# A change to a kernel

A Trainium2 kernel in Tile. Each change is traced through the code before it is run; then its result is given, and at the end why.

## The inputs

From the reference program:

~~~python
D_MODEL = 1024
BATCH = 1
SEQ = 1024
DEPTH = 1
DEC_BATCH = 1
DEC_SEQ = 256
PAST_LEN = 128
HEAD_DIM = 64
A_HEADS = 4
A_VDIM = 2 * HEAD_DIM
A_WIDTH = A_HEADS * A_VDIM
A_Q_COLS = A_HEADS * 2 * HEAD_DIM
A_K_COLS = A_HEADS * 2 * HEAD_DIM
A_V_COLS = A_HEADS * A_VDIM
B_HEADS = 8
B_KV_HEADS = 2
B_GROUP = B_HEADS // B_KV_HEADS
B_WIDTH = B_HEADS * HEAD_DIM
B_Q_COLS = B_HEADS * HEAD_DIM
B_K_COLS = B_KV_HEADS * HEAD_DIM
B_V_COLS = B_KV_HEADS * HEAD_DIM
MIX_WIDTH = A_WIDTH + B_WIDTH
IN_COLS = A_Q_COLS + A_K_COLS + A_V_COLS + B_Q_COLS + B_K_COLS + B_V_COLS
D_FF = 4 * D_MODEL
PLE_DIM = 256
GRID_W = 64
Q_BLOCK = 128
ROPE_THETA = 10000.0
ROPE_HALF = HEAD_DIM // 2
NORM_EPS = 1e-6
SUBLN_EPS = 1e-5
kernel_name = "hymba_diffattn_axialgqa_encoder"
_drawn_inputs = setup_inputs
def setup_inputs(seed: int = 0) -> dict:
    key = jax.random.key(seed)
    ks = jax.random.split(key, 24)
    f32 = jnp.float32
    def nrm(k, shape, scale):
        return jax.random.normal(k, shape, f32) * scale
    def gain(k, shape):
        return 1.0 + 0.02 * jax.random.normal(k, shape, f32)
    return {
        "x_prompt": nrm(ks[0], (BATCH, SEQ, D_MODEL), 1.0),
        "x_sample": nrm(ks[1], (DEC_BATCH, DEC_SEQ, D_MODEL), 1.0),
        "p_prompt": nrm(ks[2], (DEPTH, BATCH, SEQ, PLE_DIM), 1.0),
        "p_sample": nrm(ks[3], (DEPTH, DEC_BATCH, DEC_SEQ, PLE_DIM), 1.0),
        "w_in": nrm(ks[4], (DEPTH, D_MODEL, IN_COLS), D_MODEL ** -0.5),
        "g_mix": gain(ks[5], (DEPTH, D_MODEL)),
        "lambda_q1": nrm(ks[6], (DEPTH, HEAD_DIM), 0.1),
        "lambda_k1": nrm(ks[7], (DEPTH, HEAD_DIM), 0.1),
        "lambda_q2": nrm(ks[8], (DEPTH, HEAD_DIM), 0.1),
        "lambda_k2": nrm(ks[9], (DEPTH, HEAD_DIM), 0.1),
        "g_subln": gain(ks[10], (DEPTH, A_VDIM)),
        "g_qnorm": gain(ks[11], (DEPTH, HEAD_DIM)),
        "g_knorm": gain(ks[12], (DEPTH, HEAD_DIM)),
        "w_out": nrm(ks[13], (DEPTH, MIX_WIDTH, D_MODEL), MIX_WIDTH ** -0.5),
        "g_mlp": gain(ks[14], (DEPTH, D_MODEL)),
        "w_ff1": nrm(ks[15], (DEPTH, D_MODEL, D_FF), D_MODEL ** -0.5),
        "w_ff2": nrm(ks[16], (DEPTH, D_FF, D_MODEL), D_FF ** -0.5),
        "g_ple": gain(ks[17], (DEPTH, D_MODEL)),
        "w_ple_gate": nrm(ks[18], (DEPTH, D_MODEL, D_MODEL), D_MODEL ** -0.5),
        "w_ple_proj": nrm(ks[19], (DEPTH, PLE_DIM, D_MODEL), PLE_DIM ** -0.5),
        "g_final": gain(ks[20], (D_MODEL,)),
    }
def setup_inputs(seed=0):
    import zlib
    import numpy as np
    out = dict(_drawn_inputs(seed))
    spreads = {}
    factors = {'g_mix': 3.044,
     'lambda_q1': 4.076,
     'lambda_k2': 8.0,
     'g_subln': 4.835,
     'g_qnorm': 8.0,
     'g_knorm': 8.0,
     'g_mlp': 3.561,
     'g_ple': 8.0,
     'g_final': 2.942}
    for name, (base, spread) in spreads.items():
        noise = np.random.default_rng([zlib.crc32(name.encode()), seed]).standard_normal(out[name].shape)
        drawn = base * np.exp(spread * noise) if base else spread * noise
        out[name] = __import__('jax').numpy.asarray(drawn.astype(out[name].dtype))
    for name, factor in factors.items():
        out[name] = (out[name] * factor).astype(out[name].dtype)
    return out
~~~

## The kernel

This version passes the check below. Parts that the changes do not touch are left out, as marked.

~~~python
import collections
import contextlib
import functools
import itertools
from contextlib import ExitStack
import numpy as np
import concourse.bass as bass
import concourse.tile as tile
from concourse import mybir
from concourse.masks import make_identity
from concourse._compat import with_exitstack
F32 = mybir.dt.float32
F32R = mybir.dt.float32r
F16 = mybir.dt.float16
AF = mybir.ActivationFunctionType
ALU = mybir.AluOpType
AX = mybir.AxisListType
PSUM = bass.MemoryType.PSUM
DRAM = bass.MemoryType.DRAM
P = 128
D = 1024
KD = D // P
NP_TOK = 1024
NS_TOK = 256
T = NP_TOK + NS_TOK
NT = T // P
DFF = 4096
PLE = 256
SEGS = ((0, NP_TOK), (NP_TOK, NS_TOK))
TCH = ((0, 512), (512, 512), (1024, 256))
DISTW = 1920
DIST0 = 896
LAM_INIT = 0.2
SLOPES = [2.0 ** (-2.0 * (h + 1)) for h in range(4)]
def f(ap):
    return ap.bitcast(F32)
@with_exitstack
def encoder_kernel(ctx: ExitStack, tc: tile.TileContext, x, xT, pT, w_in, w_out, w_ff1, w_ff2, w_gate, w_proj,
                   g_mix, g_mlp, g_ple, g_subln, g_final, g_qn, g_kn, lams, rope, dist, y):
    nc = tc.nc
    pp2 = []
    LEAD = {4: 2000., 5: 2000., 6: 2000.}
    PRE = 14000
    Y = (2,0,0)
    QM = 0
    AW = (-7, -6, -5, -4)
    BW = (-6, -4)
    AVD = 2
    PHB = 4
    PLB = 4
    PB = 6
    QTB = 3
    WPB = 3
    OWV = ()
    TLAG = 1
    W1B = 7
    HNX = (1, 4)
    TRP = 4
    FIRST = ((1, 6), (6, 6), (7, 6), (5, 8))
    NBX = (1,)
    HCP = 3
    W1S = 3
    NBB = 6
    NTB = 2
    QB = 6
    W2B = 3
    W2R = 3
    ARB = 6
    AOB = 3
    LDA = 2
    LC = 500.0
    RATIO = 0.43
    V, S, G, PE = nc.vector, nc.scalar, nc.gpsimd, nc.tensor
    ON_POOL = (0,)
    dma = nc.sync.dma_start
    chain = []
    def load(*args):
        with tc.issue_after(chain[-1].ins) if chain else contextlib.nullcontext():
            chain[:] = [dma(*args)]
        return chain[0]
    def pool(name, bufs=1, side=None, space=None, stack=None):
        kw = dict(name=name, bufs=bufs, reuse_waits="tile")
        if side:
            kw["side"] = side
        if space:
            kw["space"] = space
        return (stack or ctx).enter_context(tc.tile_pool(**kw))
    cp = pool("const", side="left")
    dp = ctx.enter_context(tc.tile_pool(name="dram", bufs=1, space=DRAM))
    qd = [dp.tile([2, P, T], F32, name=f"qd{i}") for i in range(8)]
    kd = [dp.tile([2, P, T], F32, name=f"kd{i}") for i in range(5)]
    vad = [dp.tile([T, 2, P], F32, name=f"vad{i}") for i in range(4)]
    vbd = [dp.tile([T, P], F32, name=f"vbd{i}") for i in range(2)]
    md = [dp.tile([P, 4, 2, T], F32, name=f"md{i}") for i in range(2)]
    MD = {ch: md[ch // 2 % 2][:, ch % 2 + ch // 4 * 2] for ch in range(8)}
    nc.scalar.preload_act_table_set("natural_log_exp_and_others")
    ident = cp.tile([P, P], F32, name="ident")
    make_identity(nc, ident)
    mean_m = cp.tile([P, P], F32, name="mean_m")
    V.memset(mean_m, 1.0 / P)
    def col(name, src, n):
        t = cp.tile([P, n], F32, name=name)
        load(t, src)
        return t
    gmix = cp.tile([P, KD], F32, name="gmix")
    neglam = cp.tile([P, 1], F32, name="neglam")
    def rsqrt(dst, src, scale, eps, tp, n, tag):
        vv = tp.tile([P, n], F32, tag=f"{tag}v", name=f"{tag}v")
        uu = tp.tile([P, n], F32, tag=f"{tag}u", name=f"{tag}u")
        V.tensor_scalar(vv, src, scale, eps, op0=ALU.mult, op1=ALU.add)
        S.activation(uu, vv, AF.Ln)
        S.activation(dst, uu, AF.Exp, scale=-0.5)
        if n == 1:
            S.activation(uu, dst, AF.Copy, scale=-0.5)
            V.scalar_tensor_tensor(vv, dst, dst, vv, op0=ALU.mult, op1=ALU.mult)
            V.scalar_tensor_tensor(dst, vv, -3.0, uu, op0=ALU.add, op1=ALU.mult)
            return
        V.tensor_tensor(uu, dst, dst, op=ALU.mult)
        V.tensor_tensor(uu, uu, vv, op=ALU.mult)
        V.tensor_scalar(uu, uu, -0.5, 1.5, op0=ALU.mult, op1=ALU.add)
        V.tensor_tensor(dst, dst, uu, op=ALU.mult)
    rstd1 = cp.tile([P, NT], F32, name="rstd1")
    def split3(ps, pairs, start=True, stop=True):
        n = len(pairs)
        for i, (a, b) in enumerate(pairs):
            PE.matmul(ps, a, b, start=start and i == 0, stop=stop and i == n - 1)
    w_dma = []
    WHB = 10
    RAWB = 6
    def load_w(src, cols, n, rawp, wp, tag, lo_eng, between={}, dma=dma):
# ... lines 131 to 134 left out
        for kk in range(KD // kn):
            if kk in between:
                between[kk]()
            raw = rawp.tile([P, kn, n], F32, tag="raw", name=f"raw{tag}", bufs=RAWB if n == 256 else 2)
            w_dma[:] = [dma(raw, src[kk * kn * P:(kk + 1) * kn * P, c0:c0 + n].rearrange("(k p) c -> p k c", p=P))]
            a = wp.tile([P, kn, n], F32R, tag="wh", name=f"wh{tag}", **kw)
            b = wp.tile([P, kn, n], F32R, tag="wl", name=f"wl{tag}", **kw)
# ... lines 142 to 151 left out
    xh = xp.tile([P, KD, T], F32R, name="xh")
    xl = xp.tile([P, KD, T], F32R, name="xl")
    R = xp.tile([P, T], F32, name="R")
# ... lines 155 to 158 left out
    def pj(name):
        return ppj.tile([P, 512], F32, tag="pj", name=name)
# ... lines 161 to 176 left out
    def drain(gen):
        for _ in gen:
            pass
    def mm_gen(ps, pairs, step=6):
        n = len(pairs)
        for i, (a, b) in enumerate(pairs):
            PE.matmul(ps, a, b, start=i == 0, stop=i == n - 1)
            if i % step == step - 1:
                yield step * ps.free_size() * 0.422
        if n % step:
            yield (n % step) * ps.free_size() * 0.422
    def load_x(t0, n, ks=KD, k1=0, kn=4, dma=dma, tag="xr"):
        for k0 in range(k1, k1 + ks, kn):
            xr = bp.tile([P, kn, n], F32, tag=tag, name="xr", bufs=2)
            dma(xr, xT[k0 * P:(k0 + kn) * P, t0:t0 + n].rearrange("(k p) t -> p k t", p=P))
            if t0 == k0 == 0:
                load(gmix, g_mix)
            for k in range(k0, k0 + kn):
                S.activation(xh[:, k, t0:t0 + n], xr[:, k - k0], AF.Copy, scale=gmix[:, k:k + 1])
                V.scalar_tensor_tensor(xl[:, k, t0:t0 + n], xr[:, k - k0], gmix[:, k:k + 1], f(xh[:, k, t0:t0 + n]),
                                       op0=ALU.mult, op1=ALU.subtract)
    def stats_x(t0, n, dma=dma):
        for t in range(t0 // P, (t0 + n) // P):
            xt = bp.tile([P, D], F32, tag="xt", name="xt", bufs=2)
            dma(xt, x[t * P:(t + 1) * P, :])
            S.activation(xt, xt, AF.Square, accum_out=ss1[:, t:t + 1])
        t0, t1 = t0 // P, (t0 + n) // P
        rsqrt(rstd1[:, t0:t1], ss1[:, t0:t1], 1.0 / D, 1e-6, bp, t1 - t0, "r1")
    def tok_pairs(w, t):
        wh, wl = w
        c = slice(t * P, (t + 1) * P)
        pr = []
        for k in range(KD):
            pr += [(xh[:, k, c], wh[k]), (xh[:, k, c], wl[k]), (xl[:, k, c], wh[k])]
        return pr
    ss1 = bp.tile([P, NT], F32, name="ss1", bufs=1)
    cs = bp.tile([P, 2, NT, 64], F32, name="cs", bufs=1)
    rc, rs = cs[:, 0], cs[:, 1]
    gq = bp.tile([P, 64], F32, name="gq", bufs=1)
    gk = bp.tile([P, 64], F32, name="gk", bufs=1)
    def norm_rope(ps, t, nh, g):
        r1 = rstd1[:, t:t + 1]
        sq = bp.tile([P, 4, 64], F32, tag="sq", name="sq")
        zg = bp.tile([P, 4, 64], F32, tag="zg", name="zg")
# ... lines 221 to 224 left out
        ss = bp.tile([P, 4], F32, tag="ss", name="ss")
        V.tensor_reduce(out=ss[:, :nh], in_=sq[:, :nh], axis=AX.X, op=ALU.add)
        rr = bp.tile([P, 4], F32, tag="rr", name="rr")
        rsqrt(rr[:, :nh], ss[:, :nh], 1.0 / 64, 1e-6, bp, nh, f"rq{nh}")
        a = bp.tile([P, 4, 64], F32, tag="ra", name="ra")
        b = bp.tile([P, 4, 64], F32, tag="rb", name="rb")
# ... lines 231 to 238 left out
        o = bp.tile([P, 4, 64], F32, tag="ro", name="ro", bufs=3)
        V.tensor_tensor(o[:, :nh], a[:, :nh], rr[:, :nh, None].to_broadcast([P, nh, 64]), op=ALU.mult)
        return o.rearrange("p h d -> p (h d)")
    def b_unit(u, w, hook=None):
# ... lines 243 to 246 left out
        def finish(c0, cn, trp):
            for m in range(npair):
                hl = (bp.tile([P, 2, 512], F32R, tag="qkl", name="qkl", bufs=1) if kv
                      else bp.tile([P, 2, 512], F32R, tag="xr", name="qkl", bufs=2))
                S.activation(hl[:, 0, :cn], trp[m][:, :cn], AF.Copy)
                V.tensor_tensor(hl[:, 1, :cn], trp[m][:, :cn], f(hl[:, 0, :cn]), op=ALU.subtract)
                dst = kd[4] if kv else qd[4 + 2 * u + m]
                dma(dst[:, :, c0:c0 + cn].rearrange("v p t -> p v t"), f(hl[:, :, :cn]))
        def tr(args):
            o, t, c0, cn, trp = args
            for m in range(npair):
                PE.transpose(trp[m][:, t * P - c0:t * P - c0 + P], o[:, m * P:(m + 1) * P], ident)
            if (t + 1) * P == c0 + cn:
                finish(c0, cn, trp)
        for (c0, cn) in TCH:
            trp = None
            for t in range(c0 // P, (c0 + cn) // P):
# ... lines 264 to 266 left out
                ps = pss.pop(t, None) or pp1.tile([P, 512], F32, tag=tag, name="psb", bufs=2)
                if kv and t == 0:
                    pss[1] = pp1.tile([P, 512], F32, tag="pb", name="psb", bufs=2)
# ... lines 270 to 275 left out
                if kv:
                    hl = bp.tile([P, 2, 2, 64], F32R, tag="vbl", name="vbl")
# ... lines 278 to 284 left out
                if trp is None:
                    trp = [pp1.tile([P, 512], F32, tag=f"tr{m}", name="trb", bufs=2) for m in range(npair)]
# ... lines 287 to 290 left out
    def va_unit(u, w):
        for t in range(NT):
            ps = pj("psv")
            yield from mm_gen(ps[:, :256], tok_pairs(w, t))
            hl = bp.tile([P, 2, 2, P], F32R, tag="vl", name="vl")
            v3 = ps[:, :256].rearrange("p (h d) -> p h d", d=P)
            r1 = rstd1[:, t:t + 1]
            S.activation(hl[:, :, 0, :], v3, AF.Copy, scale=r1)
            V.scalar_tensor_tensor(hl[:, :, 1, :], v3, r1, f(hl[:, :, 0, :]), op0=ALU.mult, op1=ALU.subtract)
            for j in range(2):
                dma(vad[2 * u + j][t * P:(t + 1) * P], f(hl[:, j]))
    def qk_unit(dst, scale, w):
        wh, wl = w
        for (c0, cn) in TCH:
# ... lines 305 to 309 left out
            hl = zp.tile([P, 2, 512], F32R, tag="zl", name="zl")
            z = f(hl[:, 1, :cn])
            V.scalar_tensor_tensor(z, ps[:, :cn], scale, R[:, c0:c0 + cn], op0=ALU.mult, op1=ALU.mult)
            S.activation(hl[:, 0, :cn], z, AF.Copy)
            G.tensor_tensor(hl[:, 1, :cn], z, f(hl[:, 0, :cn]), op=ALU.subtract)
            dma(dst[:, :, c0:c0 + cn].rearrange("v p t -> p v t"), f(hl[:, :, :cn]))
    def qk_a(h):
        for c, dst, sc in ((512 + P * h, kd[h], 1.0), (P * h, qd[h], -0.125 / SLOPES[h])):
            w = load_w(w_in, c, P, rawp, wp, "a", G, dma=load)
            yield from qk_unit(dst, sc, w)
    def wload(c, between={}, dma=dma):
        return load_w(w_in, c, 256, bp, bp, "p", V, between, dma)
    first_x = functools.partial(load_x, 0, 256, dma=load)
    w_kv = wload(2048, {1: lambda: first_x(4, 0, 2), 2: lambda: first_x(4, 4, tag="xt")}, load)
    w_va0 = wload(1024, dma=load)
    stats_x(0, 256, load)
    load_x(256, 256, dma=load)
    load(gk, g_kn.to_broadcast([P, 64]))
    load(cs.rearrange("p a t d -> p (a t d)"), rope)
    stats_x(256, 256, load)
    load(gq, g_qn.to_broadcast([P, 64]))
    S.activation(gq, gq, AF.Copy, scale=0.125)
    def hook(t):
        if t in (0, 2, 4):
            load_x(512 + P * t, 256, dma=load)
            stats_x(512 + P * t, 256, load)
    gens = [b_unit(2, w_kv, hook), va_unit(0, w_va0)]
    for n in range(NT // 2):
        for g in gens:
            for _ in itertools.islice(g, 4 if n == 0 and g is gens[0] else 8):
                pass
    for g in gens:
        drain(g)
    gple = col("gple", g_ple, KD)
    gsub = col("gsub", g_subln, 1)
    S.activation(gsub, gsub, AF.Copy, scale=1.0 - LAM_INIT)
    lam_t = bp.tile([P, 4, 64], F32, name="lam_t", bufs=1)
    load(lam_t.rearrange("p a b -> p (a b)"), lams.to_broadcast([P, 256]))
    lam_p = bp.tile([P, 2, 64], F32, name="lam_p", bufs=1)
    V.tensor_tensor(lam_p, lam_t[:, 0::2, :], lam_t[:, 1::2, :], op=ALU.mult)
    lam_e = bp.tile([P, 2], F32, name="lam_e", bufs=1)
    V.tensor_reduce(out=lam_e, in_=lam_p, axis=AX.X, op=ALU.add)
    S.activation(lam_e, lam_e, AF.Exp)
    V.tensor_tensor(neglam, lam_e[:, 1:2], lam_e[:, 0:1], op=ALU.subtract)
    V.tensor_scalar(neglam, neglam, -LAM_INIT, None, op0=ALU.add)
    ones = bp.tile([P, P], F32, name="ones", bufs=1)
    V.memset(ones, 1.0)
    for (c0, cn) in TCH:
        ps = pj("psr")
        for t in range(c0 // P, (c0 + cn) // P):
            dg = bp.tile([P, P], F32, tag="dg", name="dg")
            V.tensor_scalar(dg, ident, rstd1[:, t:t + 1], None, op0=ALU.mult)
            PE.matmul(ps[:, t * P - c0:t * P - c0 + P], ones, dg, start=True, stop=True)
        S.activation(R[:, c0:c0 + cn], ps[:, :cn], AF.Copy)
    weave(b_unit(0, wload(1536, dma=load)), va_unit(1, wload(1280, dma=load)), 1.0)
    weave(b_unit(1, wload(1792, dma=load)), qk_a(0), 1.0)
    bs.close()
    ats = ExitStack()
    ap = pool("ap", side="left", bufs=1, stack=ats)
    pp = pool("pp", space=PSUM, bufs=1, stack=ats)
    TILES = {
        "mm": ([P, 2], F32, 4), "ll": ([P, 2], F32, 4), "rl": ([P, 2], F32, 4), "rla": ([P, 2], F32, 4),
        "o": ([P, 256], F32, 3), "osq": ([P, 256], F32, 1), "or": ([P, 256], F32, 1), "pad": ([P, 16], F32, 1),
        "kt": ([P, T], F32R, 3), f"vt{P}": ([P, NT, P], F32R, 1), "ph": ([P, 2, 256], F32R, PHB), "pl": ([P, 2, 256], F32R, PLB),
        "qt": ([P, 2, 2, 256], F32R, QTB), "p": ([P, 1024], F32, PB), "dist": ([P, DISTW], F16, 1),
# ... lines 375 to 377 left out
    MT = 0
    def tl(tag):
        shape, dt, bufs = TILES[tag]
        return ap.tile(shape, dt, tag=tag, name=tag, bufs=bufs)
# ... lines 382 to 384 left out
    def flush():
        todo, deferred[:] = deferred[:], []
        for fn in todo:
            fn()
    def load_k(i, c):
        kt = tl("kt")
        for v in range(2):
            dma(f(kt[v * 64:(v + 1) * 64, :]), kd[i][v, c * 64:(c + 1) * 64, :])
        return kt
    def load_v(src):
        n = src.shape[1]
        vt = tl(f"vt{n}")
        dma(f(vt[:]), src.rearrange("(j p) e -> p j e", p=P))
        return vt
    def load_q(i, t0):
        qt = tl("qt")
        for dup in range(2):
            if QM:
                dma(f(qt[dup * 64:(dup + 1) * 64]), qd[i][:, :, t0:t0 + 256].rearrange("v (c d) t -> d c v t", d=64))
                continue
            for c in range(2):
                dma(f(qt[dup * 64:(dup + 1) * 64, c]),
                    qd[i][:, c * 64:(c + 1) * 64, t0:t0 + 256].rearrange("v d t -> d v t"))
        return qt
# ... lines 409 to 413 left out
    PH = {n: i for i, n in enumerate(("ld", "tr", "mx", "hi", "ex", "cb", "st", "lo", "qk", "fill", "av", "fin"))}
    def at(r, ph, fn):
        rounds[r].append((PH[ph], len(rounds[r]), fn))
    def mixed_out(r, ch, t0, get):
        st = {}
        def hi():
            st["hl"] = tl("ml")
            S.activation(st["hl"][:, 0], get(), AF.Copy)
        def lo():
            hl = st["hl"]
            G.tensor_tensor(hl[:, 1], get(), f(hl[:, 0]), op=ALU.subtract)
            dma(MD[ch][:, :, t0:t0 + 256], f(hl[:]))
            md_done[ch, t0] = True
        at(r, "fin", hi)
        at(r + 1, "fin", lo)
    def plan_unit(kind, idx, t0, c, b, shared):
# ... lines 430 to 440 left out
        def start():
            if is_a:
                if ("A", idx) not in kv:
                    kv["A", idx] = [load_k(idx, i) for i in range(2)]
                st["k"] = kv["A", idx]
            else:
                j = (idx - 4) // 2
                if ("B", j) not in kv:
                    kv["B", j] = load_k(4, j)
                st["k"] = kv["B", j]
            if c == 0:
                shared["q"] = load_q(idx, t0)
        def values():
            n = ("A", idx) if is_a else ("B", (idx - 4) // 2)
            if n not in vals:
                vals[n] = load_v(vad[idx].rearrange("t v d -> t (v d)") if is_a else vbd[n[1]])
            st["v"] = vals[n]
        at(when[0] - 3, "ld", start)
        at(when[0], "st", values)
        def qk(i, cc):
            ps = pp.tile([P, 1024], F32, tag="sc", name="sc", bufs=2)
            kt = st["k"][cc] if is_a else st["k"]
            for v in range(2):
                for h0 in range(0, sn, 512):
                    n = min(512, sn)
                    PE.matmul(ps[:, h0:h0 + n], shared["q"][:, cc, v, i * P:(i + 1) * P],
                              kt[:, s0 + h0:s0 + h0 + n], start=v == 0, stop=v == 1)
            st["ps", i, cc] = ps
            return sn * 0.844
# ... lines 470 to 482 left out
        def ex(i, cc):
            p = st["p"][i, cc]
            if is_a:
                S.activation(p[:, :sn], p[:, :sn], AF.Exp, scale=-1.0, bias=st["m", i][:, cc:cc + 1],
                             accum_out=st["l", i][:, cc:cc + 1])
            else:
                S.activation(p[:, :sn], st["ps", i, cc][:, :sn], AF.Exp, scale=1.0, bias=st["m", i][:, 0:1],
                             accum_out=st["l", i][:, 0:1])
# ... lines 491 to 514 left out
        def tr(j2):
            t = pp.tile([P, 2, 256], F32, tag="tr", name="tr", bufs=2)
            for jj in range(2):
                j = 2 * j2 + jj
                for i in range(2):
                    PE.transpose(t[:, jj, i * P:(i + 1) * P], st["ws"][i][:, j * P:(j + 1) * P], ident)
            st["tr", j2] = t
            return 436.0
        def hi(j2):
            ph = tl("ph")
            S.activation(ph, st["tr", j2], AF.Copy)
            st["ph", j2] = ph
        def lo(j2):
            pl = tl("pl")
            V.tensor_tensor(pl, st["tr", j2], f(st["ph", j2][:]), op=ALU.subtract)
            st["pl", j2] = pl
        def av(j2):
            if j2 == 0:
                st["av"] = pj("av")
            ph, pl, vt = st["ph", j2], st["pl", j2], st["v"]
            js = [(s0 // P + 2 * j2 + jj, jj) for jj in range(2)]
            pr = [(vt[:, j, 0:P], ph[:, jj]) for j, jj in js]
            if is_a:
                pr += [(vt[:, j, P:2 * P], ph[:, jj]) for j, jj in js]
            pr += [(vt[:, j, 0:P], pl[:, jj]) for j, jj in js]
            for n, (x_, y_) in enumerate(pr):
                PE.matmul(st["av"][:, :256], x_, y_, start=j2 == 0 and n == 0, stop=j2 == nj - 1 and n == len(pr) - 1)
            return 109.0 * len(pr)
# ... lines 543 to 548 left out
        if is_a:
            def f1():
                o = st["o"] = tl("o")
                sq = st["sq"] = tl("osq")
                S.activation(sq, st["av"][:, :256], AF.Square)
                for i in range(2):
                    w = slice(i * P, i * P + P)
                    V.scalar_tensor_tensor(sq[:, w], ident, st["r", i][:, 1:2], sq[:, w], op0=ALU.mult, op1=ALU.add)
                S.activation(o, st["av"][:, :256], AF.Copy, scale=gsub)
            def f2():
                st["ms"] = pp.tile([P, 2, 256], F32, tag="tr", name="ms", bufs=2)[:, 0] if MT else st["av"][:, 256:]
                PE.matmul(st["ms"], mean_m, st["sq"], start=True, stop=True)
                return 430.0
            def f3():
                r = st["or"] = tl("or")
                vv = st["vv"] = tl("snv")
                uu = st["uu"] = tl("snu")
                S.activation(uu, st["ms"], AF.Ln)
                S.activation(vv, st["ms"], AF.Copy)
                S.activation(r, uu, AF.Exp, scale=-0.5)
            def f4():
                r, uu, vv, o = st["or"], st["uu"], st["vv"], st["o"]
                G.tensor_tensor(uu, r, r, op=ALU.mult)
                G.tensor_tensor(uu, uu, vv, op=ALU.mult)
                G.tensor_scalar(uu, uu, -0.5, 1.5, op0=ALU.mult, op1=ALU.add)
                G.tensor_tensor(r, r, uu, op=ALU.mult)
                G.tensor_tensor(o, o, r, op=ALU.mult)
# ... lines 576 to 581 left out
            def f1():
                if c == 0:
                    shared["mx"] = tl("o")
                x_, y_ = slice(c * 64, c * 64 + 64), slice(64 - c * 64, P - c * 64)
                tm = tl("osq")
                S.activation(tm[x_], st["av"][y_, :256], AF.Copy)
                V.tensor_tensor(shared["mx"][x_], st["av"][x_, :256], tm[x_], op=ALU.add)
# ... lines 589 to 604 left out
    def qk_dma(n):
        raws = []
        for kk in range(2):
            raw = rawp.tile([P, 4, P], F32, tag="raw", name="rawq", bufs=2)
            c0 = qk_items[n][1]
            dma(raw, w_in[kk * 512:(kk + 1) * 512, c0:c0 + P].rearrange("(k p) c -> p k c", p=P))
            raws.append(raw)
        return raws
    def qk_split(raws):
        wh, wl = [], []
        for raw in raws:
            a = wp.tile([P, 4, P], F32R, tag="wh", name="whq")
            b = wp.tile([P, 4, P], F32R, tag="wl", name="wlq")
            S.activation(a, raw, AF.Copy)
            G.tensor_tensor(b, raw, f(a[:]), op=ALU.subtract)
            wh += [a[:, i] for i in range(4)]
            wl += [b[:, i] for i in range(4)]
        return wh, wl
    qk_done = []
    def qk_rest():
        w = qk_split(qk_dma(0))
        for n, (h, col, dst, sc) in enumerate(qk_items):
# ... lines 627 to 629 left out
            for ci, (c0, cn) in enumerate(TCH):
# ... lines 631 to 635 left out
                def evac(ps=ps, c0=c0, cn=cn, dst=dst, sc=sc, eng=V if LV and not more and ci == 2 else G):
                    hl = zp.tile([P, 2, 512], F32R, tag="zl", name="zl")
                    z = f(hl[:, 1, :cn])
                    V.scalar_tensor_tensor(z, ps[:, :cn], sc, R[:, c0:c0 + cn], op0=ALU.mult, op1=ALU.mult)
                    S.activation(hl[:, 0, :cn], z, AF.Copy)
                    eng.tensor_tensor(hl[:, 1, :cn], z, f(hl[:, 0, :cn]), op=ALU.subtract)
                    dma(dst[:, :, c0:c0 + cn].rearrange("v p t -> p v t"), f(hl[:, :, :cn]))
                deferred.append(evac)
                yield 0.0
                if ci == 0 and more:
                    w = qk_split(raws)
            qk_done.append(n)
    op_state = {}
    slot_pool = {}
    def slot(tag, shape, dt, name):
        return slot_pool[tag].tile(shape, dt, tag=tag, name=name, bufs=1)
    def open_slots(pool_, tags):
        for tag in tags:
            slot_pool[tag] = pool_
            size = {"H": 2560, "L": 2560, "W": 1024, "Q": 1280, "T": 512}[tag[0]]
            slot(tag, [P, size], F32, tag)
    def open_out_proj():
        xs.close()
        fr = pool("fr", side="right")
        open_slots(fr, [f"H{i}" for i in range(7)] + [f"W{i}" for i in range(9)])
        op_state["h"] = [slot(f"H{j}", [P, 2560], F32, "h_sb") for j in range(NT // 2)]
    TORD = (0, 1, 2, 3, 8, 9, 4, 5, 6, 7)
    def h_row(t):
        j, half = divmod(TORD.index(t), 2)
        return op_state["h"][j][:, half * D:half * D + D]
    RO = 1
    LV = 0
    raw_n = itertools.count()
    ow_n = itertools.count()
    mt_n = itertools.count()
    def opw_dma(ch):
        n = next(raw_n) % 2
        raws = [op_state["h"][2 * n + i + RO][:, 2 * D:] for i in range(2)]
        for i in range(2):
            dma(raws[i], w_out[ch * P:(ch + 1) * P, i * 512:i * 512 + 512])
        return raws
    def opw_split(raws):
        n = next(ow_n) % 5
        if n < 2:
            w = slot(f"H{5 + n}", [P, 2, D], F32R, "ow")
            a, b = w[:, 0], w[:, 1]
        else:
            a, b = (slot(f"W{2 * n - 4 + i}", [P, D], F32R, "ow")[:] for i in range(2))
        for i, raw in enumerate(raws):
            c = slice(i * 512, i * 512 + 512)
            S.activation(a[:, c], raw, AF.Copy)
            G.tensor_tensor(b[:, c], raw, f(a[:, c]), op=ALU.subtract)
        return a, b
    def out_proj(chs, ws, ahead, banks, first):
        raws = []
        for n, ch in enumerate(chs):
            if n >= len(ws):
                raws.append(opw_dma(ch))
                if len(raws) == 2:
                    for _ in range(Y[0]):
                        yield 0.0
# ... lines 697 to 702 left out
        for it, t in enumerate(TORD):
            while any((ch, t // 2 * 256) not in md_done for ch in chs):
                yield 0.0
            mt = slot(f"W{6 + next(mt_n) % 2}", [P, 4, 2, P], F32R, "mt")
            d = dma(f(mt[:]), md[0 if first else 1][:, :, :, t * P:(t + 1) * P])
            if first:
                with tc.issue_after(d.ins):
                    for t_ in TORD[it + 2 if it else 0:it + 3]:
                        dma(h_row(t_), x[t_ * P:(t_ + 1) * P])
            if it == 0:
                for _ in range(Y[2]):
                    yield 0.0
            for n0 in range(0, D, 512):
                ps = banks[nb % len(banks)]("pso")
                nb += 1
                pr = []
                for i in range(4):
                    mh, ml = (mt[:, i, v, :] for v in range(2))
                    a, b = (w[:, n0:n0 + 512] for w in ws[i])
                    pr += [(mh, a), (mh, b), (ml, a)]
                yield from mm_gen(ps, pr, 3)
                def evac(ps=ps, t=t, n0=n0):
                    h = h_row(t)[:, n0:n0 + 512]
                    V.tensor_tensor(h, ps, h, op=ALU.add)
                deferred.append(evac)
                yield 0.0
            if not first:
                op_done.append(t)
            if ahead and it in (2, 5):
                ahead.pop(0)()
    w_next = []
    op_done = []
    def side_work():
        yield from qk_rest()
        flush()
        open_out_proj()
        chs2 = (2, 3, 6, 7)
        ahead = []
        for ch in chs2[:2]:
            box = []
            ahead.append(lambda ch=ch: w_next.append(opw_split(opw_dma(ch))))
        yield from out_proj((0, 1, 4, 5), [], ahead, [pj], True)
        yield from out_proj(chs2, w_next, None, banks2, False)
# ... lines 746 to 755 left out
    for r in range(min(rounds), last + 1):
        cost = 0.0
        todo = sorted(rounds[r], key=lambda q: q[:2])
        for ph, _, fn in todo:
            if ph < PH["fill"]:
                cost += fn() or 0.0
        flush()
        lead = sum((fn_ph == PH["av"]) * LC for fn_ph, _, _ in todo)
        owed += max((cost + lead) * (RATIO if r > 6 else 0.0), LEAD.get(r, 0.0))
        while owed > 0:
            d = next(side, None)
            if not d:
                owed = 0.0
# ... lines 769 to 775 left out
    HT = T // 2
    HP = NT // 2
    HC = HCP * P
    HS = (slice(0, HC), slice(HC, HT))
    pp2.append(pool("pp2", space=PSUM, bufs=1))
    bank = lambda tag, name: pj(name) if tag == "pj" else pp2[0].tile([P, 512], F32, tag=tag, name=name, bufs=2)
    banks2.append(lambda name: bank("f2", name))
    fl = pool("fl", side="left")
    open_slots(fl, [f"L{i}" for i in range(1, 8)] + ["W9", "T2"])
    HSLOT = {1: 0, 6: 1, 7: 2, 5: 3, 4: 5, 2: 6, 3: 4}
    LO = {i: slot(f"L{i}", [P, 4, HT], F32R, f"nlo{i}") for i in range(1, 8)}
    HI = {}
    nts = ExitStack()
    ntp = pool("ntp", side="left", stack=nts)
    gbc = [f(LO[i][:, :, HT - P:]) for i in (2, 3)]
    gd = dp.tile([1, D], F32, name="gd")
    dma(gd, g_mlp)
    for i in range(2):
        dma(gbc[i], gd[:, i * 512:i * 512 + 512].to_broadcast([P, 512]).rearrange("p (k t) -> p k t", t=P))
    hd = [dp.tile([P, HP, D], F32, name=f"hd{i}") for i in range(2)]
    NP1 = DFF // 256
    NB = NP1 // 2
    ad = {i: [dp.tile([2, P, HT], F32, name=f"ad{i}_{b}") for b in range(NB)] for i in range(1, 8)}
    hn = {}
    w1_n = itertools.count()
    def w1_load(p, kh):
        raw = slot(("W8", "W9", "W10")[next(w1_n) % 3], [P, 4, 256], F32, "w1r")
        dma(raw, w_ff1[kh * 512:kh * 512 + 512, p * 256:(p + 1) * 256].rearrange("(k p) c -> p k c", p=P))
        w1raw.setdefault(p, []).append(raw)
    def mlp_norm(t):
        j, half = divmod(TORD.index(t), 2)
        h = h_row(t)
        dma(hd[half][:, j], h)
        pos = 2 * j + half
        hn[t] = (slot("W3", [P, D], F32, "hn") if pos in HNX else
                 ntp.tile([P, D], F32, tag="hn", name="hn", bufs=2))
        ss = ntp.tile([P, 1], F32, tag="nss", name="nss", bufs=2)
        S.activation(hn[t], h, AF.Square, accum_out=ss)
        rs = ntp.tile([P, 1], F32, tag="nrs", name="nrs", bufs=2)
        rsqrt(rs, ss, 1.0 / D, 1e-6, ntp, 1, f"n{half}")
        for i in range(2):
            c = slice(i * 512, i * 512 + 512)
            V.scalar_tensor_tensor(hn[t][:, c].rearrange("p (k t) -> p k t", t=P),
                                   h[:, c].rearrange("p (k t) -> p k t", t=P), rs, gbc[i], op0=ALU.mult, op1=ALU.mult)
    quarter = {}
    def mlp_transpose(pos):
        j, half = divmod(pos, 2)
        src = hn.pop(TORD[pos])
        for kh in range(2):
            tr = pp2[0].tile([P, 4, P], F32, tag="f1" if pos % 2 and pos < TRP else "tr", name="trn", bufs=2)
            for k in range(4):
                PE.transpose(tr[:, k], src[:, (kh * 4 + k) * P:(kh * 4 + k + 1) * P], ident)
            if j in NBX and kh == 0:
                if half == 0:
                    quarter[j] = slot("W2", [P, 2, 4, P], F32, "nb")
                b = quarter[j][:, half]
            else:
                b = ntp.tile([P, 4, P], F32, tag="nb", name="nb", bufs=NBB)
            quarter[j, kh, half] = b
            S.activation(b, tr, AF.Copy)
            yield 436.0
        if half and j < HP - 1:
            for i, b in mlp_sums(j):
                if j >= DIRECT.get(i, HP):
                    n_split(i, slice(j * P, (j + 1) * P), V, b)
                else:
                    G.dma_start(f(LO[i][:, :, j * P:(j + 1) * P]), b)
    DIRECT = {1: 1, 6: 2, 7: 3, 4: 3, 5: 3}
    def mlp_sums(j):
        b11, b21, b12, b22 = (quarter.pop((j, kh, half)) for half in range(2) for kh in range(2))
        def sum_(x, y, op, n):
            if n < 2 or j == HP - 1:
                b = ntp.tile([P, 4, P], F32, tag="nt", name="nt", bufs=NTB)
            else:
                b = op_state["h"][n + 1][:, 2 * D:].rearrange("p (k t) -> p k t", t=P)
            V.tensor_tensor(b, x, y, op=op)
            return b
# ... lines 853 to 861 left out
    def transposes():
        for pos in range(NT):
            yield from mlp_transpose(pos)
    O1 = (1, 6, 7, 5, 4, 2, 3)
    WSLOT = dict(zip(O1, (3, 6, 7, 0, 1, 4, 5)))
    WN = {}
    def w1_ops(p):
        r0, r1 = w1raw.pop(p)
        a11, a12, a21, a22 = r0[:, :, 0:P], r1[:, :, 0:P], r0[:, :, P:], r1[:, :, P:]
        ws = WN[p] = {}
        GS = G if p else V
        def split(i, src, eng=V):
            hl = slot(f"W{WSLOT[i]}", [P, 2, 4, P], F32R, "w1")
            h, l = ws[i] = hl[:, 0], hl[:, 1]
            S.activation(h, src, AF.Copy)
            eng.tensor_tensor(l, src, f(h), op=ALU.subtract)
        split(1, a11)
        t = slot("W2", [P, 2, 4, P], F32, "w1s")
        s3, s2 = t[:, 0], t[:, 1]
        GS.tensor_tensor(s3, a11, a21, op=ALU.subtract)
        GS.tensor_tensor(s2, a22, s3, op=ALU.subtract)
        yield
        split(6, s2)
        yield
        s4 = slot("T2", [P, 4, P], F32, "w1s")
        GS.tensor_tensor(s4, a12, s2, op=ALU.subtract)
        split(7, s3)
        yield
        s1 = slot("W2", [P, 4, P], F32, "w1s")
        GS.tensor_tensor(s1, a21, a22, op=ALU.add)
        split(5, s1)
        yield
        split(4, a22, GS)
        yield
        split(2, a12, GS)
        yield
        split(3, s4)
        if 0 < p < NP1 - 1:
            w1_load(p + 1, 1)
            if p + 2 < NP1:
                w1_load(p + 2, 0)
        yield
    def n_split(i, c, lo_eng, src=None):
        if src is None:
            src = f(LO[i][:, :, c])
        if i not in HI:
            HI[i] = slot(f"H{HSLOT[i]}", [P, 4, HT], F32R, f"nhi{i}")
        S.activation(HI[i][:, :, c], src, AF.Copy)
        lo_eng.tensor_tensor(LO[i][:, :, c], src, f(HI[i][:, :, c]), op=ALU.subtract)
    trs, steps, normed = transposes(), 0, 0
    w1raw = {}
    def first(i):
        n_split(i, slice(0, min(HC, DIRECT.get(i, HP) * P)), V)
    ahead = [(4 * HCP + 1, 6, lambda: next(ops0))] + [(4 * HCP + 1, n, lambda i=i: first(i)) for i, n in FIRST]
    for n, c in enumerate(side):
        flush()
        if n == 0:
            w1_load(0, 0)
            w1_load(0, 1)
            ops0 = w1_ops(0)
        while normed < len(op_done):
            mlp_norm(op_done[normed])
            normed += 1
        if c and n % 2 and steps < 2 * (len(op_done) - TLAG):
            next(trs)
            steps += 1
        if ahead and ahead[0][0] <= steps and ahead[0][1] <= normed:
            ahead.pop(0)[2]()
    flush()
    while normed < len(op_done):
        mlp_norm(op_done[normed])
        normed += 1
    drain(trs)
    for _, _, fn in ahead:
        fn()
    slots = itertools.cycle(("f1", "pj", "f2", "tr"))
    q_n = itertools.count()
    class Unit1:
        qs = {}
        def __init__(self, p, halves):
            self.p, self.halves = p, halves
            self.q = self.qs.setdefault(p, {})
        def put(self, i):
            tag = next(slots)
            wh, wl = WN[self.p][i]
            pss = []
# ... lines 948 to 959 left out
            def q(n):
                if n not in self.q:
                    t = slot(f"Q{next(q_n) % 3}", [P, 2, HT], F32, "q")
                    for x, m in enumerate((1, 6) if n in (1, 6) else (7, 5)):
                        self.q[m] = t[:, x]
                return self.q[n][:, c]
            def out(n, fi, th):
                if fi == th:
                    V.scalar_tensor_tensor(q(n), q(n), 0.0, q(n), op0=ALU.max, op1=ALU.mult)
                else:
                    S.activation(q(n), q(n), AF.Relu)
                    S.activation(q(n), q(n), AF.Square)
                if h == 1 and n != 6:
                    keep(n, self.q[n])
            def keep(n, t):
                dma(ad[{1: 1, 7: 2, 5: 4}.get(n, n)][self.p // 2][self.p % 2], t)
# ... lines 976 to 997 left out
            def keep(i, t):
                dma(ad[i][self.p // 2][self.p % 2], t)
# ... lines 1000 to 1025 left out
    NM = NB * len(O2)
    OPS = {}
    AR, WR, acc = {}, {}, {}
    AOS, WOS, ARS, WRS = ("H0", "H2", "H3"), ("H1", "L7", "L5"), ("L1", "L6"), ("W8", "W9", "Q0", "Q1", "Q2", "Q3")
    WSRC = {1: ((0, 0),), 7: ((1, 1), (0, 1)), 6: ((1, 0),), 4: (), 5: ((0, 1), (0, 0)), 3: ((1, 1),), 2: ((1, 0),)}
    KTS = ("W3", "W6", "W7", "W0", "W1", "W4", "W5", "W2")
# ... lines 1032 to 1067 left out
    hq = {}
    def h_of(j, half, n):
        return hq[half, n][:, j]
    def load_h(half, n, tag):
        t = hq[half, n] = slot(tag, [P, HP, 512], F32, "hq")
        dma(t, hd[half][:, :, n * 512:n * 512 + 512])
    BANKS = ("f2 pj f1 f2 tr", "pj tr f1 f2 pj", "f2 tr f1 pj tr", "f2 pj f1 f2 tr", "tr pj f1 f2 pj",
# ... lines 1075 to 1092 left out
        def add(e, d, x):
            e.tensor_tensor(d, d, x, op=ALU.add)
# ... lines 1095 to 1131 left out
    FORD = [TORD[2 * j + h] for h in (1, 0) for j in range(HP)]
    gw, pw, n3 = [], [], {}
    g_n = itertools.count()
    def w_raw(src):
        n = next(g_n)
        t = slot("W10" if n < 4 else f"W{8 + n % 2}", [P, D], F32, "graw")
        dma(t, src)
        return t
    def gate_w(k, tags):
        raw = w_raw(w_gate[k * P:(k + 1) * P, :])
        if len(tags) == 1:
            t = slot(tags[0], [P, 2, D], F32R, "gw")
            a, b = t[:, 0], t[:, 1]
        else:
            a, b = (slot(t, [P, D], F32R, "gw")[:] for t in tags)
        S.activation(a, raw, AF.Copy, scale=gple[:, k:k + 1])
        V.scalar_tensor_tensor(b, raw, gple[:, k:k + 1], f(a), op0=ALU.mult, op1=ALU.subtract)
        gw.append((a, b))
    def proj_w(k, tag):
        raw = w_raw(w_proj[k * P:(k + 1) * P, :])
        t = slot(tag, [P, 2, D], F32R, "pw")
        S.activation(t[:, 0], raw, AF.Copy)
        V.tensor_tensor(t[:, 1], raw, f(t[:, 0]), op=ALU.subtract)
        pw.append((t[:, 0], t[:, 1]))
    gi_n = itertools.count()
    def h_half(t, n):
        j, half = divmod(TORD.index(t), 2)
        return h_of(j, half, n)
    def gate_input(t):
        n3_ = slot(("H5", "L4")[next(gi_n) % 2], [P, 2, KD, P], F32R, "n3")
        n3h, n3l = n3_[:, 0], n3_[:, 1]
        for n in range(2):
            tr = pp2[0].tile([P, 4, P], F32, tag="tr", name="trg", bufs=2)
# ... lines 1165 to 1168 left out
        ss = gq_.tile([P, 2], F32, tag="gss", name="gss")
        for n in range(2):
            jk = gq_.tile([P, 512], F32, tag="yt", name="gjk", bufs=4)
            S.activation(jk, h_half(t, n), AF.Square, accum_out=ss[:, n:n + 1])
        V.tensor_tensor(ss[:, 0:1], ss[:, 0:1], ss[:, 1:2], op=ALU.add)
        rn = gq_.tile([P, 1], F32, tag="grn", name="grn")
        rsqrt(rn, ss[:, 0:1], 1.0 / D, 1e-6, gq_, 1, "grs")
        S.activation(rn, rn, AF.Copy, scale=-1.0)
        return n3h, n3l, rn
    QUADS = {2: (0, 0, "H6"), 3: (0, 1, "L2"), 4: (1, 0, "H4"), 5: (1, 1, "L3")}
# ... lines 1179 to 1201 left out
    for ti, t in enumerate(FORD):
# ... lines 1203 to 1206 left out
        pr_ = gq_.tile([P, 2, P], F32, tag="pr", name="pr")
        dma(pr_, pT[:, t * P:(t + 1) * P].rearrange("(k p) t -> p k t", p=P))
        p_h = gq_.tile([P, 2, P], F32R, tag="p_h", name="p_h")
        p_l = gq_.tile([P, 2, P], F32R, tag="p_l", name="p_l")
# ... lines 1211 to 1213 left out
        ss = gq_.tile([P, 3], F32, tag="fss", name="fss")
# ... lines 1215 to 1218 left out
        def gate(i):
# ... lines 1220 to 1226 left out
            e = gq_.tile([P, 512], F32, tag="ge", name="ge", bufs=3)[:, :nn]
            d = gq_.tile([P, 512], F32, tag="gd", name="gd")[:, :nn]
# ... lines 1229 to 1235 left out
        def embed(i):
            n0, nn = pieces[i]
            n = slice(n0, n0 + nn)
            pq = banks[1][i][:, :nn]
            pr = []
            for k in range(2):
                pr += [(p_h[:, k], pw[k][0][:, n]), (p_h[:, k], pw[k][1][:, n]), (p_l[:, k], pw[k][0][:, n])]
            split3(pq, pr)
            return pq
        def add(i, e, pq):
            n0, nn = pieces[i]
            n = slice(n0, n0 + nn)
            V.tensor_tensor(e, pq, e, op=ALU.mult)
            h = h_half(t, n0 // 512)[:, n0 % 512:n0 % 512 + nn]
            (V if last else G).tensor_tensor(h, h, e, op=ALU.subtract)
            S.activation(e, h, AF.Square, accum_out=ss[:, i:i + 1])
# ... lines 1252 to 1263 left out
        rf = gq_.tile([P, 1], F32, tag="rf", name="rf")
        rsqrt(rf, ss[:, 0:1], 1.0 / D, 1e-6, gq_, 1, "rf")
        for n0 in range(0, D, 512):
            n = slice(n0, n0 + 512)
            yt = gq_.tile([P, 512], F32, tag="yt", name="yt", bufs=4)
            V.scalar_tensor_tensor(yt, h_half(t, n0 // 512), rf, gfin[:, n], op0=ALU.mult, op1=ALU.mult)
            dma(y[t * P:(t + 1) * P, n], yt)
def _rope_tables():
    def angles(s):
        rows = s // 64
        r = np.repeat(np.arange(rows), 64).astype(np.float32)
        c = np.tile(np.arange(64), rows).astype(np.float32)
        fr = np.float32(10000.0) ** (-np.arange(0, 32, 2).astype(np.float32) / np.float32(32))
        fr = fr.astype(np.float32)
        return r[:, None] * fr, c[:, None] * fr
    cs, sn = [], []
    for s in (NP_TOK, NS_TOK):
        ar, ac = angles(s)
        cs.append(np.concatenate([np.cos(ar), np.cos(ar), np.cos(ac), np.cos(ac)], 1))
        sn.append(np.concatenate([-np.sin(ar), np.sin(ar), -np.sin(ac), np.sin(ac)], 1))
    return np.concatenate(cs).astype(np.float32), np.concatenate(sn).astype(np.float32)
def kernel(x_prompt, x_sample, p_prompt, p_sample, w_in, g_mix, lambda_q1, lambda_k1, lambda_q2, lambda_k2, g_subln,
           g_qnorm, g_knorm, w_out, g_mlp, w_ff1, w_ff2, g_ple, w_ple_gate, w_ple_proj, g_final):
    import concourse.bacc as _bacc
    from concourse.bass_utils import run_bass_kernel_spmd as _run
    c = np.ascontiguousarray
    x = np.concatenate([np.asarray(x_prompt)[0], np.asarray(x_sample)[0]])
    pe = np.concatenate([np.asarray(p_prompt)[0, 0], np.asarray(p_sample)[0, 0]])
    rope = c(np.stack(_rope_tables()).reshape(2, NT, P, 64).transpose(2, 0, 1, 3).reshape(P, -1))
    dist = np.abs(np.arange(P)[:, None] - (np.arange(DISTW)[None, :] - DIST0)).astype(np.float16)
    arrays = {
        "x": c(x), "xT": c(x.T), "pT": c(pe.T),
        "w_in": c(np.asarray(w_in)[0]), "w_out": c(np.asarray(w_out)[0]),
        "w_ff1": c(np.asarray(w_ff1)[0]), "w_ff2": c(np.asarray(w_ff2)[0]),
        "w_gate": c(np.asarray(w_ple_gate)[0]), "w_proj": c(np.asarray(w_ple_proj)[0]),
        "g_mix": c(np.asarray(g_mix)[0].reshape(KD, P).T), "g_mlp": c(np.asarray(g_mlp)[0].reshape(1, D)),
        "g_ple": c(np.asarray(g_ple)[0].reshape(KD, P).T), "g_subln": c(np.asarray(g_subln)[0].reshape(P, 1)),
        "g_final": c(np.asarray(g_final).reshape(1, D)),
        "g_qn": c(np.asarray(g_qnorm)[0].reshape(1, 64)), "g_kn": c(np.asarray(g_knorm)[0].reshape(1, 64)),
        "lams": c(np.concatenate([np.asarray(a)[0] for a in (lambda_q1, lambda_k1, lambda_q2, lambda_k2)])
                  .reshape(1, 256)),
        "rope": rope, "dist": dist,
    }
    nc = _bacc.Bacc("TRN2", target_bir_lowering=False, num_devices=1)
    args = [nc.dram_tensor(f"in_{n}", a.shape, mybir.dt.from_np(a.dtype), kind="ExternalInput").ap()
            for n, a in arrays.items()]
    yo = nc.dram_tensor("y", (T, D), F32, kind="ExternalOutput").ap()
    with tile.TileContext(nc, schedule_with_timeline_sim=True) as tc:
        encoder_kernel(tc, *args, yo)
    r = _run(nc, [{f"in_{n}": a for n, a in arrays.items()}], core_ids=[0])
    out = np.asarray(r.results[0]["y"])
    return out[None, :NP_TOK], out[None, NP_TOK:]
~~~

## The check

Each version is built for the chip and then run in the instruction-level simulator with its race detector on. The run must end, and the outputs must be finite and agree with the reference within bounds. A version can fail by a data race, a semaphore race, a deadlock, NaN or inf, wrong values, a read of memory that it has not written, or a refusal by the build. The simulator fills memory that was never written with NaN and refuses most reads of bytes that still belong to an earlier tile. Tile gives a tile its slot at its first write; tiles of one tag take their slots in the order in which the code first writes them, while other ready work may be reordered; a deadlock over slots is found when the kernel is built. The race detector takes semaphore waits and drains, with what follows from them, as order. Queue order serves between TensorE's matmuls and transposes, except in the row-tile case below; on another engine it does not order a compute instruction's write after an earlier compute instruction's read, whatever the distance. It also counts as data races, when nothing orders them, two engines on one PSUM bank and 32-partition quadrant, reads included; two matmuls from different row tiles of one tiling mode into one bank and quadrant; and two Pool instructions in which different Q7 cores both read or both write the same 16 partitions, the cores being counted from each operand's start partition. A wait on an engine's compute instruction covers its earlier compute instructions. Most reads of SBUF or PSUM bytes last written under another tensor's name are refused, padding included.

## Change 1, to the kernel above

~~~diff
--- before.py
+++ after.py
@@ -41,7 +41,7 @@
     pp2 = []
     LEAD = {4: 2000., 5: 2000., 6: 2000.}
     PRE = 14000
-    Y = (2,0,0)
+    Y = (2,0,2)
     QM = 0
     AW = (-7, -6, -5, -4)
     BW = (-6, -4)
@@ -103,6 +103,9 @@
         load(t, src)
         return t
     gmix = cp.tile([P, KD], F32, name="gmix")
+    gmlp = cp.tile([P, KD], F32, name="gmlp")
+    eps6 = cp.tile([P, 1], F32, name="eps6")
+    V.memset(eps6, 1e-6)
     neglam = cp.tile([P, 1], F32, name="neglam")
     def rsqrt(dst, src, scale, eps, tp, n, tag):
         vv = tp.tile([P, n], F32, tag=f"{tag}v", name=f"{tag}v")
@@ -341,6 +344,7 @@
     for g in gens:
         drain(g)
     gple = col("gple", g_ple, KD)
+    load(gmlp, g_mlp)
     gsub = col("gsub", g_subln, 1)
     S.activation(gsub, gsub, AF.Copy, scale=1.0 - LAM_INIT)
     lam_t = bp.tile([P, 4, 64], F32, name="lam_t", bufs=1)
@@ -667,7 +671,6 @@
     LV = 0
     raw_n = itertools.count()
     ow_n = itertools.count()
-    mt_n = itertools.count()
     def opw_dma(ch):
         n = next(raw_n) % 2
         raws = [op_state["h"][2 * n + i + RO][:, 2 * D:] for i in range(2)]
@@ -703,7 +706,7 @@
         for it, t in enumerate(TORD):
             while any((ch, t // 2 * 256) not in md_done for ch in chs):
                 yield 0.0
-            mt = slot(f"W{6 + next(mt_n) % 2}", [P, 4, 2, P], F32R, "mt")
+            mt = slot(("W6", "W7", "W8")[it % 3 if first or it < 6 else it % 2], [P, 4, 2, P], F32R, "mt")
             d = dma(f(mt[:]), md[0 if first else 1][:, :, :, t * P:(t + 1) * P])
             if first:
                 with tc.issue_after(d.ins):
@@ -787,11 +790,6 @@
     HI = {}
     nts = ExitStack()
     ntp = pool("ntp", side="left", stack=nts)
-    gbc = [f(LO[i][:, :, HT - P:]) for i in (2, 3)]
-    gd = dp.tile([1, D], F32, name="gd")
-    dma(gd, g_mlp)
-    for i in range(2):
-        dma(gbc[i], gd[:, i * 512:i * 512 + 512].to_broadcast([P, 512]).rearrange("p (k t) -> p k t", t=P))
     hd = [dp.tile([P, HP, D], F32, name=f"hd{i}") for i in range(2)]
     NP1 = DFF // 256
     NB = NP1 // 2
@@ -811,12 +809,14 @@
                  ntp.tile([P, D], F32, tag="hn", name="hn", bufs=2))
         ss = ntp.tile([P, 1], F32, tag="nss", name="nss", bufs=2)
         S.activation(hn[t], h, AF.Square, accum_out=ss)
-        rs = ntp.tile([P, 1], F32, tag="nrs", name="nrs", bufs=2)
-        rsqrt(rs, ss, 1.0 / D, 1e-6, ntp, 1, f"n{half}")
-        for i in range(2):
-            c = slice(i * 512, i * 512 + 512)
-            V.scalar_tensor_tensor(hn[t][:, c].rearrange("p (k t) -> p k t", t=P),
-                                   h[:, c].rearrange("p (k t) -> p k t", t=P), rs, gbc[i], op0=ALU.mult, op1=ALU.mult)
+        u, v, rs = (ntp.tile([P, 1], F32, tag=f"n{n}{half}", name=f"n{n}", bufs=1) for n in "uvr")
+        S.activation(u, ss, AF.Ln, scale=1.0 / D, bias=eps6)
+        S.activation(rs, u, AF.Exp, scale=-0.5)
+        S.activation(u, rs, AF.Copy, scale=-0.5)
+        G.tensor_scalar(v, ss, 1.0 / D, 1e-6, op0=ALU.mult, op1=ALU.add)
+        G.tensor_scalar(v, v, rs, rs, op0=ALU.mult, op1=ALU.mult)
+        G.tensor_scalar(rs, v, -3.0, u, op0=ALU.add, op1=ALU.mult)
+        S.activation(hn[t], h, AF.Copy, scale=rs)
     quarter = {}
     def mlp_transpose(pos):
         j, half = divmod(pos, 2)
@@ -867,6 +867,9 @@
     WN = {}
     def w1_ops(p):
         r0, r1 = w1raw.pop(p)
+        for k in range(KD):
+            r = (r0, r1)[k // 4][:, k % 4]
+            G.tensor_scalar(r, r, gmlp[:, k:k + 1], 1.0, op0=ALU.mult, op1=ALU.mult)
         a11, a12, a21, a22 = r0[:, :, 0:P], r1[:, :, 0:P], r0[:, :, P:], r1[:, :, P:]
         ws = WN[p] = {}
         GS = G if p else V
@@ -908,14 +911,14 @@
             HI[i] = slot(f"H{HSLOT[i]}", [P, 4, HT], F32R, f"nhi{i}")
         S.activation(HI[i][:, :, c], src, AF.Copy)
         lo_eng.tensor_tensor(LO[i][:, :, c], src, f(HI[i][:, :, c]), op=ALU.subtract)
-    trs, steps, normed = transposes(), 0, 0
+    trs, steps, normed, ops0 = transposes(), 0, 0, None
     w1raw = {}
     def first(i):
         n_split(i, slice(0, min(HC, DIRECT.get(i, HP) * P)), V)
     ahead = [(4 * HCP + 1, 6, lambda: next(ops0))] + [(4 * HCP + 1, n, lambda i=i: first(i)) for i, n in FIRST]
     for n, c in enumerate(side):
         flush()
-        if n == 0:
+        if len(op_done) >= 6 and ops0 is None:
             w1_load(0, 0)
             w1_load(0, 1)
             ops0 = w1_ops(0)
@@ -1296,7 +1299,7 @@
         "w_in": c(np.asarray(w_in)[0]), "w_out": c(np.asarray(w_out)[0]),
         "w_ff1": c(np.asarray(w_ff1)[0]), "w_ff2": c(np.asarray(w_ff2)[0]),
         "w_gate": c(np.asarray(w_ple_gate)[0]), "w_proj": c(np.asarray(w_ple_proj)[0]),
-        "g_mix": c(np.asarray(g_mix)[0].reshape(KD, P).T), "g_mlp": c(np.asarray(g_mlp)[0].reshape(1, D)),
+        "g_mix": c(np.asarray(g_mix)[0].reshape(KD, P).T), "g_mlp": c(np.asarray(g_mlp)[0].reshape(KD, P).T),
         "g_ple": c(np.asarray(g_ple)[0].reshape(KD, P).T), "g_subln": c(np.asarray(g_subln)[0].reshape(P, 1)),
         "g_final": c(np.asarray(g_final).reshape(1, D)),
         "g_qn": c(np.asarray(g_qnorm)[0].reshape(1, 64)), "g_kn": c(np.asarray(g_knorm)[0].reshape(1, 64)),
~~~

### Trace

1. Hunks in order.
 - `Y = (2,0,2)`: two extra `yield 0.0` at `it == 0` of each `out_proj`.
 - `gmlp` [P,8] and `eps6` [P,1] are added to the const pool, with `V.memset(eps6, 1e-6)`.
 - `load(gmlp, g_mlp)` is added after `gple`.
 - `mt_n` goes; `mt` rotates over W6, W7, W8 instead of W6, W7.
 - `gbc`, the DRAM tile `gd` and three DMAs go, among them writes into the last 128 columns of LO[2] and LO[3].
 - `mlp_norm`: `rsqrt` and the gain multiply become tags nu/nv/nr with suffix 0 or 1, on S and G.
 - `w1_ops`: eight in-place G multiplies on the raw weights.
 - `ops0` starts as None; its loads move from `n == 0` to `len(op_done) >= 6`.
 - Host: `g_mlp` becomes (KD,P).T.

2. Y. `for _ in range(Y[2]): yield 0.0` sits after the `mt` DMA. In the round loop a falsy `d` sets `owed = 0.0`, so side work moves later by a couple of rounds. Could something be reached too early? The second `out_proj` reads `banks2`, extended by `banks2.append(...)` after the rounds; later is the safe direction. Unfinished side work is consumed by `for n, c in enumerate(side)`. A few lines of `out_proj` are left out (697 to 702); nothing is assumed from them. Closed.

3. New constants. `eps6` is written by the memset before any Ln. `gmlp` is [128,8] and the host array is `reshape(KD, P).T`, also [128,8], loaded long before `w1_ops`. Names differ from every other printed const tile. Growth is 36 bytes of data, two small padded tiles per partition; the phase totals cannot be formed from the printed lines.

4. `mt` ring. The index is `it % 3 if first or it < 6 else it % 2`.
 - First `out_proj`: it 0..9 gives W6 W7 W8 W6 W7 W8 W6 W7 W8 W6.
 - Second: it 0..5 gives W6 W7 W8 W6 W7 W8, then it 6..9 gives W6 W7 W6 W7.
 - The last `mt` in W8 is it = 5 of the second pass.
 - Size: [P,4,2,P] fp32r is 1024 words; a W slot is 1024 words. W8 is opened by `range(9)`.

 Does `opw_split` touch W8? For n = 2, 3, 4 it takes W0/W1, W2/W3, W4/W5, and n < 2 takes H5, H6. No.

5. W8 is also the first of `("W8", "W9", "W10")` in `w1_load`. At the old place (`n == 0`) the raw weight would take W8 while later `mt` tiles wanted it, and `w1_ops(0)` reads that raw only after 13 transpose steps. Does the new guard prevent this cycle? `op_done.append(t)` runs after both column halves of an iteration, and only when not `first`. Length 6 therefore means it = 5 has written its W8 tile and issued all its matmuls. The next suspension is inside it = 6, which uses W6. The W8 order in code is mt(2), mt(5), w1r, with no `mt` behind it. The raw DMA waits only for the matmuls of it = 5, which need nothing from the raw. Closed.

6. Is `ops0` set before `next(ops0)`? The entry needs steps >= 13, and steps grow only while `steps < 2 * (len(op_done) - TLAG)`, so 13 needs at least 8 done. The guard fires at 6, earlier in the same loop body. `op_done` passes 6 with suspensions still left in iterations 6 to 9, and unless all of it ran before this loop the guard is met. If `ahead` is not consumed in the loop, the calls after it find `ops0` set. The lambda reads the same function-level name.

7. First step of `ops0`: `split(1, a11)` writes W3 and `s3`, `s2` write W2. `hn` for pos 1 and 4 uses W3; pos 4 is transposed at steps 9 and 10. The W2 quarter of j = 1 is summed when the generator resumes after pos 3, at step 9. Both precede step 13. The weights of W2/W3 from `opw_split` number 3 belong to the first `out_proj`; the second uses numbers 4 to 7, that is W4/W5, H5, H6, W0/W1. Closed.

8. `mlp_norm`, arithmetic. Take m = ss/D + 1e-6. u = ln m, rs = m^-0.5, u = -0.5 rs, v = m, then v = m rs², and rs = (v − 3)(−0.5 rs) = rs(3 − m rs²)/2. That is the Newton step `rsqrt` performs for n == 1. `S.activation(hn[t], h, AF.Copy, scale=rs)` gives h·rs without the gain.

9. `mlp_norm`, order. G overwrites `rs` after S reads it in `S.activation(u, rs, ...)`; G reads the new `u`, so it waits for that S instruction. G's own earlier read of `rs` is followed by a read of `v` written by the same instruction, a true dependency that carries a wait. S rewrites `u` after Exp read it; the Copy reads Exp's result, so it also waits. Single-buffered nu0, nv0, nr0 return two norms later, after their readers release them; within each tag the first writes follow code order. Tile count: formerly nss×2, nrs×2 and four rsqrt tiles, 8; now nss×2 and six, 8. Equal.

10. Operand legality. The G operands are SBUF fp32, no PSUM; the scalars are [P,1] fp32 pointers, both of one dtype in `rs, rs`. Ln takes immediate scale and pointer bias; Copy takes pointer scale. The Trainium skill allows bias and scale as immediates or per-partition pointers on ACTIVATE. Its two-pointer dtype rule is stated for the Vector engine, and would hold here too. All G instructions start at partition 0 and span 128, so each core keeps its 16 partitions.

11. Gain moved into W1. `r = (r0, r1)[k // 4][:, k % 4]` is [P,256]; raw partition p of block k holds row k·128 + p, and `gmlp[p, k]` is g[k·128 + p]. For k = 0, 3, 4, 7 the blocks are r0[0], r0[3], r1[0], r1[3]. `w1raw[p]` holds kh 0 then kh 1. N·diag(g)·W is unchanged, and every Strassen combination is formed from a11..a22 after the scaling. `w1raw.pop(p)` means each raw is scaled once. Is `hn` used elsewhere with gain expected? Only `src = hn.pop(TORD[pos])`. Closed.

12. Removed `gbc`. Did any later read depend on those bytes? They lay in columns 512 to 639 of LO[2] and LO[3], the j = 4 block. `if half and j < HP - 1` writes only j 0..3; the j = 4 path is in lines left out. A product reading gain values there would already have been wrong, so real sums must overwrite or bypass them. `first(i)` covers at most columns 0 to 383. The names L2 and L3 now take their slots at the j = 0 G DMA; nothing printed needs them earlier.

13. The weighing. The riskiest new access is the third `mt` in W8 against `w1r`; `len(op_done) >= 6` with `it % 2` from it = 6 closes it. Second is the gain transfer, closed by matching layouts in step 11. What remains is a small unprintable space margin and the left-out lines. The forecast is that the version passes.

Verdict before the run: it passes the check (chance of passing: 85 in 100).

### Result

The version passed the check. It also gave the right result on a Trainium2 chip.

## Why change 1 passed

A near version deadlocked:

~~~text
DeadlockException: Deadlock detected!
Tile mt_9792 (needed by I-9793, InstDMACopy from kernel.py::710) is waiting for a slot of tag 'W8' of pool 'fr' (bufs=1); all of that tag's slots are held by w1r_9737.
Tile mt_10036 (needed by I-10037, InstDMACopy from kernel.py::710) is waiting for a slot of tag 'W6' of pool 'fr' (bufs=1); all of that tag's slots are held by mt_9850.
Tile mt_10109 (needed by I-10110, InstDMACopy from kernel.py::710) is waiting for a slot of tag 'W7' of pool 'fr' (bufs=1); all of that tag's slots are held by mt_9908.
[cut]
~~~

From that version to this one:

~~~diff
--- before.py
+++ after.py
@@ -912,5 +912,5 @@
         S.activation(HI[i][:, :, c], src, AF.Copy)
         lo_eng.tensor_tensor(LO[i][:, :, c], src, f(HI[i][:, :, c]), op=ALU.subtract)
-    trs, steps, normed = transposes(), 0, 0
+    trs, steps, normed, ops0 = transposes(), 0, 0, None
     w1raw = {}
     def first(i):
@@ -919,5 +919,5 @@
     for n, c in enumerate(side):
         flush()
-        if n == 0:
+        if len(op_done) >= 6 and ops0 is None:
             w1_load(0, 0)
             w1_load(0, 1)
~~~

The weakest place is tag `W8`, now shared by the third `mt` buffer and the first raw W1 tile (`w1_load` starts its rotation at "W8"). Tiles of one tag take the slot in the order in which the code first writes them. `if len(op_done) >= 6 and ops0 is None:` puts that raw behind every `mt` in `W8`: the index `it % 3 if first or it < 6 else it % 2` uses `W8` last at it = 5 of the second `out_proj`, and `op_done` reaches 6 only after that iteration. From it = 6 the buffers are `W6` and `W7`.

The near version loads at `n == 0`. The message shows the effect: an `mt` waits for `W8`, held by `w1r_9737`. The raw's readers in `w1_ops(0)` are written only once steps >= 13, which needs eight tiles done. Later code alone would not block them, since ready work may be reordered. But the raw in `W8` is `r0`, held until its last reader, the add of `a21` and `a22` into `s1`, has run. That add writes `W2`, held by the tile of `s3` and `s2` until `split(6, s2)` and `split(7, s3)` have run, and these write `W6` and `W7`. In both tags these come behind the last `mt` tiles, which wait for matmuls that cannot finish while an `mt` is blocked: a cycle. The `W6` and `W7` waits are likely links of it: an earlier `mt` in each is held until its matmuls have run, and their PSUM tiles come, in tag order, behind those of the blocked `mt`; the cut message does not show this.

`ops0` starts as None, so the guard fires once and before `next(ops0)`. The deciding rule is the check's tag-order rule with the code's rotation; the message confirms it.

The trace in hindsight. Step 5 decided it: it names the `W8` cycle of the old place and closes it with the guard and the `it % 2` tail, as the near version's message bears out. Step 6 adds that `ops0` exists before its use: 13 steps need eight done, and the guard fires at six. Step 12 rested partly on left-out lines for the j = 4 block of LO[2] and LO[3], and step 13 left the space margin open; the build, the simulator's result and the right result on the chip settle both for this version. The order in `mlp_norm` (step 9) and the moved gain (step 11) are borne out as well.

To carry over. When a rotating buffer is extended into a slot that a later phase also uses, check that the later phase's first write comes, in code order, after the rotation's last use of that slot, especially if the later tile's readers depend on the rotation's consumers.
